# Moving the Pool engine's weight-residual splits, read-vector product and chunk-tail products onto the Vector engine

A Trainium2 kernel in raw Bass, reviewed for correctness before it was run.

## The reference

~~~python
import math
import jax, jax.numpy as jnp
from jax import lax
import numpy as np
D_MODEL = 1024
BATCH = 1
SEQ = 256
DEPTH = 1
MIX_WIDTH = D_MODEL
HEAD_DIM = 64
RWKV_WIDTH = MIX_WIDTH // 2
RWKV_HEADS = RWKV_WIDTH // HEAD_DIM
MOBA_WIDTH = MIX_WIDTH - RWKV_WIDTH
MOBA_HEADS = MOBA_WIDTH // HEAD_DIM
DECAY_LORA = 64
ICLR_LORA = 64
GATE_LORA = 128
DECAY_SCALE = math.exp(-0.5)
GN_EPS = 64e-5
MOBA_BLOCK = 256
MOBA_TOPK = 3
MOBA_Q_CHUNK = 32
MEM_LEN = 256
XATTN_HEADS = 4
XATTN_HEAD_DIM = D_MODEL // XATTN_HEADS
D_FF = 4 * D_MODEL
NORM_EPS = 1e-6
RWKV_IN = 3 * RWKV_WIDTH + DECAY_LORA + ICLR_LORA + GATE_LORA
MOBA_IN = 3 * MOBA_WIDTH
IN_WIDTH = RWKV_IN + MOBA_IN
kernel_name = "hymba_rwkv7_moba_xattn_sqrelu"
def rms_norm(x, g):
    xf = x.astype(jnp.float32)
    y = xf * lax.rsqrt(jnp.mean(xf * xf, axis=-1, keepdims=True) + NORM_EPS)
    return y * g.astype(jnp.float32)
def rwkv7_time_mix(z, mu, w0, w_up, a0, a_up, g_up, k_k, k_a, r_k, ln_w, ln_b):
    z = z.astype(jnp.float32)
    B, T, _ = z.shape
    H, N = RWKV_HEADS, HEAD_DIM
    z_prev = jnp.pad(z, ((0, 0), (1, 0), (0, 0)))[:, :-1]
    z = z + (z_prev - z) * mu
    r, k, v, wd, ad, gd = jnp.split(
        z, [RWKV_WIDTH, 2 * RWKV_WIDTH, 3 * RWKV_WIDTH,
            3 * RWKV_WIDTH + DECAY_LORA, 3 * RWKV_WIDTH + DECAY_LORA + ICLR_LORA], axis=-1)
    decay = jnp.exp(-DECAY_SCALE * jax.nn.sigmoid(w0 + jnp.tanh(wd) @ w_up))
    a = jax.nn.sigmoid(a0 + ad @ a_up)
    g = jax.nn.sigmoid(gd) @ g_up
    kk = k * k_k
    k = k * (1.0 + (a - 1.0) * k_a)
    hd = lambda t: t.reshape(B, T, H, N)
    r, k, v, decay, a, kk = hd(r), hd(k), hd(v), hd(decay), hd(a), hd(kk)
    kk = kk / jnp.maximum(jnp.sqrt(jnp.sum(kk * kk, axis=-1, keepdims=True)), 1e-12)
    def step(S, inp):
        r_t, w_t, k_t, v_t, kk_t, a_t = inp
        sa = jnp.einsum('bhvk,bhk->bhv', S, -kk_t)
        S = (S * w_t[:, :, None, :] + sa[..., None] * (kk_t * a_t)[:, :, None, :]
             + v_t[..., None] * k_t[:, :, None, :])
        y = jnp.einsum('bhvk,bhk->bhv', S, r_t)
        return S, y
    tm = lambda t: jnp.swapaxes(t, 0, 1)
    S0 = jnp.zeros((B, H, N, N), jnp.float32)
    _, ys = lax.scan(step, S0, (tm(r), tm(decay), tm(k), tm(v), tm(kk), tm(a)))
    y = tm(ys)
    m = jnp.mean(y, axis=-1, keepdims=True)
    var = jnp.mean((y - m) ** 2, axis=-1, keepdims=True)
    y = ((y - m) * lax.rsqrt(var + GN_EPS)).reshape(B, T, RWKV_WIDTH) * ln_w + ln_b
    bonus = jnp.sum(r * k * r_k, axis=-1, keepdims=True) * v
    return (y + bonus.reshape(B, T, RWKV_WIDTH)) * g
def moba_attention(q, k, v):
    B, T, _ = q.shape
    H, D, BLK, QC = MOBA_HEADS, HEAD_DIM, MOBA_BLOCK, MOBA_Q_CHUNK
    Tp = ((T + BLK - 1) // BLK) * BLK
    nb = Tp // BLK
    nc = Tp // QC
    pad = lambda t: jnp.pad(t, ((0, 0), (0, Tp - T), (0, 0))).reshape(B, Tp, H, D).transpose(0, 2, 1, 3)
    q, k, v = pad(q), pad(k), pad(v)
    kb = k.reshape(B, H, nb, BLK, D)
    vb = v.reshape(B, H, nb, BLK, D)
    kmean = jnp.mean(kb.astype(jnp.float32), axis=3)
    gate = jnp.einsum('bhtd,bhnd->bhtn', q.astype(jnp.float32), kmean)
    own = jnp.arange(Tp) // BLK
    past = jnp.arange(nb)[None, :] < own[:, None]
    gate = jnp.where(past, gate, -jnp.inf)
    n_sel = min(MOBA_TOPK, nb)
    _, idx = lax.top_k(gate, n_sel)
    valid = idx < own[None, None, :, None]
    scale = HEAD_DIM ** -0.5
    chunk = lambda t: jnp.moveaxis(t.reshape(B, H, nc, QC, *t.shape[3:]), 2, 0)
    gather = jax.vmap(jax.vmap(lambda t, i: t[i]))
    def attend(args):
        c, q_c, idx_c, val_c = args
        q0 = c * QC
        ob = q0 // BLK
        k_own = lax.dynamic_index_in_dim(kb, ob, axis=2, keepdims=False)
        v_own = lax.dynamic_index_in_dim(vb, ob, axis=2, keepdims=False)
        k_sel = gather(kb, idx_c)
        v_sel = gather(vb, idx_c)
        s_sel = jnp.einsum('bhqd,bhqnkd->bhqnk', q_c, k_sel).astype(jnp.float32) * scale
        s_sel = jnp.where(val_c[..., None], s_sel, -jnp.inf).reshape(B, H, QC, n_sel * BLK)
        s_own = jnp.einsum('bhqd,bhkd->bhqk', q_c, k_own).astype(jnp.float32) * scale
        qpos = q0 + jnp.arange(QC)
        kpos = ob * BLK + jnp.arange(BLK)
        s_own = jnp.where(kpos[None, :] <= qpos[:, None], s_own, -jnp.inf)
        p = jax.nn.softmax(jnp.concatenate([s_sel, s_own], axis=-1), axis=-1)
        p_sel = p[..., :n_sel * BLK].reshape(B, H, QC, n_sel, BLK)
        p_own = p[..., n_sel * BLK:]
        return (jnp.einsum('bhqnk,bhqnkd->bhqd', p_sel, v_sel.astype(jnp.float32))
                + jnp.einsum('bhqk,bhkd->bhqd', p_own, v_own.astype(jnp.float32)))
    outs = lax.map(attend, (jnp.arange(nc), chunk(q), chunk(idx), chunk(valid)))
    out = jnp.moveaxis(outs, 0, 2).reshape(B, H, Tp, D)[:, :, :T]
    return out.transpose(0, 2, 1, 3).reshape(B, T, MOBA_WIDTH)
def memory_cross_attention(u, m, w_q, w_kv, w_o):
    B, T, _ = u.shape
    q = (u @ w_q).reshape(B, T, XATTN_HEADS, XATTN_HEAD_DIM)
    k, v = jnp.split(m @ w_kv, 2, axis=-1)
    k = k.reshape(B, MEM_LEN, XATTN_HEADS, XATTN_HEAD_DIM)
    v = v.reshape(B, MEM_LEN, XATTN_HEADS, XATTN_HEAD_DIM)
    s = jnp.einsum('bthd,bmhd->bhtm', q, k).astype(jnp.float32) * (XATTN_HEAD_DIM ** -0.5)
    p = jax.nn.softmax(s, axis=-1)
    o = jnp.einsum('bhtm,bmhd->bthd', p, v.astype(jnp.float32)).reshape(B, T, D_MODEL)
    return o @ w_o
def setup_inputs(seed: int = 0) -> dict:
    key = jax.random.key(seed)
    ks = jax.random.split(key, 26)
    L = DEPTH
    f32 = jnp.float32
    nrm = lambda k, shape, s: jax.random.normal(k, shape, f32) * s
    return {
        "x": nrm(ks[0], (BATCH, SEQ, D_MODEL), 1.0),
        "mem": nrm(ks[1], (BATCH, MEM_LEN, D_MODEL), 1.0),
        "norm_mix": 1.0 + nrm(ks[2], (L, D_MODEL), 0.02),
        "w_in": nrm(ks[3], (L, D_MODEL, IN_WIDTH), D_MODEL ** -0.5),
        "rwkv_mu": jax.random.uniform(ks[4], (L, RWKV_IN), f32),
        "rwkv_w0": jax.random.uniform(ks[5], (L, RWKV_WIDTH), f32, -3.0, 1.0),
        "rwkv_w_up": nrm(ks[6], (L, DECAY_LORA, RWKV_WIDTH), 0.1 * DECAY_LORA ** -0.5),
        "rwkv_a0": nrm(ks[7], (L, RWKV_WIDTH), 0.1),
        "rwkv_a_up": nrm(ks[8], (L, ICLR_LORA, RWKV_WIDTH), 0.1 * ICLR_LORA ** -0.5),
        "rwkv_g_up": nrm(ks[9], (L, GATE_LORA, RWKV_WIDTH), GATE_LORA ** -0.5),
        "rwkv_k_k": 0.85 + nrm(ks[10], (L, RWKV_WIDTH), 0.02),
        "rwkv_k_a": 1.0 + nrm(ks[11], (L, RWKV_WIDTH), 0.02),
        "rwkv_r_k": nrm(ks[12], (L, RWKV_HEADS, HEAD_DIM), 0.1),
        "rwkv_ln_w": 1.0 + nrm(ks[13], (L, RWKV_WIDTH), 0.02),
        "rwkv_ln_b": nrm(ks[14], (L, RWKV_WIDTH), 0.01),
        "w_mix_out": nrm(ks[15], (L, MIX_WIDTH, D_MODEL), MIX_WIDTH ** -0.5),
        "norm_xattn": 1.0 + nrm(ks[16], (L, D_MODEL), 0.02),
        "norm_mem": 1.0 + nrm(ks[17], (L, D_MODEL), 0.02),
        "w_xq": nrm(ks[18], (L, D_MODEL, D_MODEL), D_MODEL ** -0.5),
        "w_xkv": nrm(ks[19], (L, D_MODEL, 2 * D_MODEL), D_MODEL ** -0.5),
        "w_xo": nrm(ks[20], (L, D_MODEL, D_MODEL), D_MODEL ** -0.5),
        "norm_ffn": 1.0 + nrm(ks[21], (L, D_MODEL), 0.02),
        "w_ff1": nrm(ks[22], (L, D_MODEL, D_FF), D_MODEL ** -0.5),
        "w_ff2": nrm(ks[23], (L, D_FF, D_MODEL), D_FF ** -0.5),
        "norm_final": 1.0 + nrm(ks[24], (D_MODEL,), 0.02),
    }
def reference(x, mem, norm_mix, w_in, rwkv_mu, rwkv_w0, rwkv_w_up, rwkv_a0, rwkv_a_up,
              rwkv_g_up, rwkv_k_k, rwkv_k_a, rwkv_r_k, rwkv_ln_w, rwkv_ln_b, w_mix_out,
              norm_xattn, norm_mem, w_xq, w_xkv, w_xo, norm_ffn, w_ff1, w_ff2, norm_final):
    h = x.astype(jnp.float32)
    for l in range(DEPTH):
        u = rms_norm(h, norm_mix[l])
        z = u @ w_in[l]
        y_rwkv = rwkv7_time_mix(z[..., :RWKV_IN], rwkv_mu[l], rwkv_w0[l], rwkv_w_up[l],
                                rwkv_a0[l], rwkv_a_up[l], rwkv_g_up[l], rwkv_k_k[l],
                                rwkv_k_a[l], rwkv_r_k[l], rwkv_ln_w[l], rwkv_ln_b[l])
        q, k, v = jnp.split(z[..., RWKV_IN:], 3, axis=-1)
        y_moba = moba_attention(q, k, v)
        h = h + jnp.concatenate([y_rwkv, y_moba], axis=-1) @ w_mix_out[l]
        h = h + memory_cross_attention(rms_norm(h, norm_xattn[l]), rms_norm(mem, norm_mem[l]),
                                       w_xq[l], w_xkv[l], w_xo[l])
        a = jnp.square(jax.nn.relu(rms_norm(h, norm_ffn[l]) @ w_ff1[l]))
        h = h + a @ w_ff2[l]
    return rms_norm(h, norm_final).astype(x.dtype)
_drawn_inputs = setup_inputs
def setup_inputs(seed=0):
    import zlib
    import numpy as np
    out = dict(_drawn_inputs(seed))
    spreads = {}
    factors = {'norm_mix': 3.729,
     'rwkv_w_up': 8.0,
     'rwkv_a0': 3.055,
     'rwkv_a_up': 3.557,
     'rwkv_k_k': 200.0,
     'rwkv_k_a': 6.699,
     'rwkv_ln_w': 49.143,
     'rwkv_ln_b': 172.425,
     'norm_xattn': 8.0,
     'norm_mem': 8.0,
     'norm_ffn': 16.98,
     'norm_final': 23.547}
    for name, (base, spread) in spreads.items():
        noise = np.random.default_rng([zlib.crc32(name.encode()), seed]).standard_normal(out[name].shape)
        drawn = base * np.exp(spread * noise) if base else spread * noise
        out[name] = __import__('jax').numpy.asarray(drawn.astype(out[name].dtype))
    for name, factor in factors.items():
        out[name] = (out[name] * factor).astype(out[name].dtype)
    return out
~~~

## The kernel before

This version passed the check below.

Parts that the change does not touch are left out, as marked.

~~~python
import math
from contextlib import ExitStack
import concourse.bass as bass
from concourse import mybir
D, T, M = 1024, 256, 256
KT = D // 128
RW, NH, HD = 512, 8, 64
NP = RW // 128
CH, BLK = 32, 16
NCH = T // CH
NG = 4
DECAY = math.exp(-0.5)
GN_EPS, NORM_EPS = 64e-5, 1e-6
XH, XD = 4, 256
NF = 8
NT = T // 128
NRAW, NSPLIT = 3, 3
NEG = -1e30
PARAMS = [("norm_mix", 8), ("norm_mem", 8), ("norm_xattn", 8), ("norm_ffn", 8), ("norm_final", 8),
          ("rwkv_mu", 14), ("rwkv_w0", 4), ("rwkv_a0", 4), ("rwkv_k_k", 4), ("rwkv_k_a", 4),
          ("rwkv_r_k", 4), ("rwkv_ln_w", 4), ("rwkv_ln_b", 4)]
ROW = {}
for _n, _c in PARAMS:
    ROW[_n] = sum(c for _, c in ROW.values()), _c
NROW = sum(c for _, c in PARAMS)
# ... lines 26 to 42 left out
UNITS = units()
OUTS = []
# ... lines 45 to 47 left out
OUT_OF_HALF = {_s: _o for _o, _x in enumerate(OUTS) for _s in range(_x[1], _x[2] + 1)}
FIRST = {_x[3]: _o for _o, _x in reversed(list(enumerate(OUTS)))}
KIND = {_x[3]: [_o for _o, _y in enumerate(OUTS) if _y[3] == _x[3]] for _x in OUTS}
LAST = {_x[3]: _o for _o, _x in enumerate(OUTS)}
QUARTERS = []
# ... lines 53 to 56 left out
                     ((0, 0), (2, 0), (0, 1), (1, 0), (1, 1), (2, 1), (3, 0), (3, 1))]
    elif UNITS[_u][0] in ("mv", "xv"):
        QUARTERS += [(2 * _u + _i, _p) for _p in range(2) for _i in range(2)]
    elif _u == len(UNITS) - 1:
        QUARTERS += [(2 * _u + _i, _p) for _p in range(2) for _i in range(2)]
    elif UNITS[_u][4] != 1 or _late is None:
        QUARTERS += [(2 * _u + _i, _p) for _i in range(2) for _p in range(2)]
BEGUN, DONE = {}, {}
for _q, (_s, _) in enumerate(QUARTERS):
    BEGUN.setdefault(_s, _q)
    DONE[_s] = _q
ENDS = {DONE[_x[2]]: _o for _o, _x in enumerate(OUTS)}
AFTER = {_q + 1: _o for _q, _o in ENDS.items()}
def nth(o):
    return sum(x[3] == OUTS[o][3] for x in OUTS[:o])
POOL_SPLITS = [*range(3, 12, 2), *range(21, 2 * OUTS[FIRST["mix"]][0], 2)]
def rests(s):
    pool = sum(x <= s for x in POOL_SPLITS)
    return s + 1 - pool, pool
FILL_START = 3
FILL_EARLY = 3, 2, 1, 1, 4, 1, 1, 0, 0, 1, 0, 2, 1, 2, 3, 3, 3, 2
FILL_GROUP = ((1, 1, 0, 1, 1, 1, 0, 1, 1, 1),
              (2, 1, 1, 1, 1, 1, 2, 1, 1, 1),
              (0, 0, 0, 1, 1, 1, 0, 0, 0, 0),
              (3, 0, 0, 1, 0, 1, 1, 0, 0, 1))
FILL_PHI = 1, 1
FILL_STATE = 0, 1, 2, 1, 1, 2, 1
FILL_END = 2, 1, 1, 0, 0
FILL_MIX = 1, 0, 1, 0
FILL_CROSS = (1, 3, 0, 1), (2, 1, 1, 1), (1, 2, 1, 1), (0, 1, 1, 1), (1, 1, 0, 0)
def in_order(do):
    step = [0]
    def moba():
        i, part = divmod(step[0], 3)
# ... lines 91 to 166 left out
PHASE = {_x[3]: 2 * (_x[2] + 1) for _x in OUTS}
# ... lines 168 to 194 left out
def build(nc, io, out):
    f32, f32r = mybir.dt.float32, mybir.dt.float32r
    ALU, ACT, AX = mybir.AluOpType, mybir.ActivationFunctionType, mybir.AxisListType
    ctx = ExitStack()
    with ctx:
        def sb(name, shape, dt=f32):
            return ctx.enter_context(nc.sbuf_tensor(name, shape, dt))
        def sem(name):
            return ctx.enter_context(nc.semaphore(name))
# ... lines 204 to 228 left out
        AR = sb("AR", [128, NP, NT, 2, 128])
        btok = sb("btok", [128, NT, RW])
        U = sb("U", [128, 2 * NH, 128])
        X = sb("X", [128, 4, 512])
# ... lines 233 to 252 left out
        PHI = flat(X[:, :, :])[:, 0:6 * 256].rearrange("p (c h k) -> p c h k", c=6, h=NP)
# ... lines 254 to 257 left out
        gate_up = AR[:, 0, :, :, :].rearrange("p n a t -> p (n a t)")
        xqT = zT[:, 0:8, :]
        sq_out = neu[:, :, :, :].rearrange("p a b c -> p (a b c)")[:, 0:D]
        diagonal = [x.rearrange("p (n c) -> p n c", n=NT) for x in (prob[:, 1, :], probT[:, 0, :])]
        square, square_sum = s1[:, 0:2, :], s2[:, 0:2, :]
        h_tok, ostage = xval, by_token(xkey[:, :, :])
        gain_out, hid_sq = flat(s0[:, :, :]), flat(s3[:, :, :]).rearrange("p (n c) -> p n c", n=2)
        fin = sb("fin", [128, 10])
        r_sq, sq_sum, first_sum, root = fin[:, 0:2], fin[:, 2:6], fin[:, 6:8], fin[:, 8:10]
        bank = [ctx.enter_context(nc.psum_tensor(f"bank{i}", [128, 512], f32)) for i in range(8)]
        B, dense_bank = bank[0:6], bank[6:8]
        out_acc = [[bank[2 * n + j] for j in range(2)] for n in range(NT)]
        raw_in = [sem(f"raw_in{i}") for i in range(NRAW)]
        x_in, mem_in, mix_in = [sem("x_in0"), sem("x_in1")], sem("mem_in"), sem("mix_in")
        act_sums, act_root, dve_diag, pe_spread_rms = sem("act_sums"), sem("act_root"), sem("dve_diag"), sem("pe_spread_rms")
        dve_copy, act_rest, act_factor, pool_tails, pool_R = sem("dve_copy"), sem("act_rest"), sem("act_factor"), sem("pool_tails"), sem("pool_R")
        params_in, lora_in, gate_in, out_done = sem("params_in"), sem("lora_in"), sem("gate_in"), sem("out_done")
        hi_done, lo_done, pool_lo, dense_mm, out_taken = sem("hi_done"), sem("lo_done"), sem("pool_lo"), sem("dense_mm"), sem("out_taken")
        pool_const, pool_link, act_link, dve_link = sem("pool_const"), sem("pool_link"), sem("act_link"), sem("dve_link")
        pe_params, dve_params = sem("pe_params"), sem("dve_params")
        pe_load, act_op, dve_op = sem("pe_load"), sem("act_op"), sem("dve_op")
        pe_square, pool_square = sem("pe_square"), sem("pool_square")
        act_rms, dve_rms = sem("act_rms"), sem("dve_rms")
        act_hidden, dve_hidden = sem("act_hidden"), sem("dve_hidden")
        dve_shift, act_gates, pe_lora, act_lora = sem("dve_shift"), sem("act_gates"), sem("pe_lora"), sem("act_lora")
        dve_sums, act_exp = sem("dve_sums"), sem("act_exp")
        act_kk, pe_kk, dve_kk, act_kkroot, dve_kkinv = sem("act_kk"), sem("pe_kk"), sem("dve_kk"), sem("act_kkroot"), sem("dve_kkinv")
        pe_spread, dve_kk_all, dve_A, dve_B = sem("pe_spread"), sem("dve_kk_all"), sem("dve_A"), sem("dve_B")
        dve_keys, dve_reads = sem("dve_keys"), sem("dve_reads")
        pe_bonus, dve_bonus = sem("pe_bonus"), sem("dve_bonus")
        pe_btok, act_btok, dve_ktok, pe_vtok, act_vtok = sem("pe_btok"), sem("act_btok"), sem("dve_ktok"), sem("pe_vtok"), sem("act_vtok")
        pe_mats, dve_mats, pe_nmat, dve_nmat = sem("pe_mats"), sem("dve_mats"), sem("pe_nmat"), sem("dve_nmat")
        pe_pow2, act_pow2, dve_pow2 = sem("pe_pow2"), sem("act_pow2"), sem("dve_pow2")
# ... lines 291 to 322 left out
        def tokens_of(n):
            return slice(128 * n, 128 * n + 128)
        def split_views(s):
            u, i = divmod(s, 2)
            k = 8
# ... lines 328 to 338 left out
            return {"x": 0, "mem": 4, "mix": 8, "xo": 12}[what] + j
        def load_bank(m, q):
            return B[q] if m == 0 else B[4 + q % 2]
        block = ctx.enter_context(nc.Block())
        @block.sync
        def _(sp):
            sp.dma_start(prow[0:8, :], io["norm_mix"].rearrange("l (r p) -> (l r) p", p=128)).then_inc(mix_in, 16)
            x = io["x"].rearrange("b (n p) d -> p (b n) d", p=128)
            for half in range(2):
                c = slice(512 * half, 512 * half + 512)
                sp.dma_start(stage[0][:, :, c], x[:, :, c]).then_inc(x_in[half], 16)
            def load_unit(u):
                what, src, r, c, _ = UNITS[u]
                if u >= NRAW:
                    sp.wait_ge(hi_done, 2 * (u - NRAW) + 2)
                    by_dve, by_pool = rests(2 * (u - NRAW) + 1)
                    sp.wait_ge(lo_done, by_dve)
                    if by_pool:
                        sp.wait_ge(pool_lo, by_pool)
                w = io[src].rearrange("l (k p) n -> p (l k) n", p=128)
                k, n = (4, 512) if what == "f2" else (8, 256)
                sp.dma_start(raw[:, u % NRAW, :].rearrange("p (k c) -> p k c", k=k),
                             w[:, r:r + k, c:c + n]).then_inc(raw_in[u % NRAW], 16)
            load_unit(0)
            for name, (r, c) in ROW.items():
                if name != "norm_mix":
                    v = io[name]
                    v = v.rearrange("l h d -> (l h d)") if len(v.shape) == 3 else \
                        v.rearrange("l d -> (l d)") if len(v.shape) == 2 else v
                    sp.dma_start(prow[r:r + c, :], v.rearrange("(r p) -> r p", p=128)).then_inc(params_in, 16)
            sp.dma_start(lora_up[0:64, :], io["rwkv_w_up"].rearrange("l r c -> (l r) c")).then_inc(lora_in, 16)
            sp.dma_start(lora_up[64:128, :], io["rwkv_a_up"].rearrange("l r c -> (l r) c")).then_inc(lora_in, 16)
            sp.dma_start(stage[1], io["mem"].rearrange("b (n p) d -> p (b n) d", p=128)).then_inc(mem_in, 16)
            for u in range(1, len(UNITS)):
                load_unit(u)
                if u == len(UNITS) - 8:
                    sp.wait_ge(dve_gate, 4)
                    sp.dma_start(gain_out, io["norm_final"].unsqueeze(0).to_broadcast([128, D])).then_inc(gain_in, 16)
            o = out.rearrange("b (n p) d -> p (b n) d", p=128)
            for n in range(NT):
                for j, done in enumerate((act_final, dve_final)):
                    c = slice(512 * j, 512 * j + 512)
                    sp.wait_ge(done, n + 1)
                    sp.dma_start(o[:, n, c], ostage[:, n, c]).then_inc(out_done, 16)
            sp.wait_ge(out_done, 64)
        @block.gpsimd
        def _(pool):
            n = [0]
            def link(ins):
                n[0] += 1
                ins.then_inc(pool_link, 1)
                pool.wait_ge(pool_link, n[0])
            def select(ap, pattern, base, cm, op=ALU.is_ge, fill=0.0):
                link(nc.gpsimd.affine_select(out=ap, in_=ap, compare_op=op, fill=fill, base=base,
# ... lines 393 to 395 left out
            nc.gpsimd.memset(eps[:, 0:1], NORM_EPS)
            nc.gpsimd.memset(ones[:, :], 1.0 / D).then_inc(pool_const, 1)
            for t, v in ((hblock, 1.0 / HD), (maskX, 1.0), (mask_d, 1.0), (mask_n, 1.0), (ind, 1.0), (indT, 1.0),
                         (causal, 0.0)):
# ... lines 400 to 407 left out
            select(ind[:, :, :], [[-128, NP], [HD, 8]], HD - 1, -1)
            it = indT[:, :, :].rearrange("j n (b k) -> j n b k", b=2)
            select(it, [[-2, NP], [-1, 2], [0, HD]], 0, 1, ALU.is_equal)
            for part in range(4):
                m = maskX[:, part, :]
                select(m, [[1, 128]], 0 if part % 2 else -1, -1)
                select(m.rearrange("p (c r) -> p c r", r=CH), [[-CH, 128 // CH], [0, CH]], 0, 1)
            for m, sign in ((mask_d, -1), (mask_n, 1)):
                select(m[:, :], [[-sign, 128]], -1, sign)
                mb = m[:, :].rearrange("p (c r) -> p c r", r=BLK)
                select(mb, [[-BLK, 128 // BLK], [0, BLK]], 0, 1)
                select(mb, [[BLK, 128 // BLK], [0, BLK]], BLK - 1, -1)
            link(nc.gpsimd.tensor_tensor(maskX[:, 0, :], maskX[:, 0, :], mask_d[:, :], ALU.subtract))
            nc.gpsimd.affine_select(out=causal[:, :, :], in_=causal[:, :, :], compare_op=ALU.is_ge, fill=NEG, base=0,
                                    pattern=[[128, NT], [-1, 256]], channel_multiplier=1).then_inc(pool_const, 1)
            def split_lo(s):
                pool.wait_ge(hi_done, s + 1)
                r, view = split_views(s)
                nc.gpsimd.tensor_tensor(view(w_lo), r, view(w_hi).bitcast(f32), ALU.subtract).then_inc(pool_lo, 1)
            for s in POOL_SPLITS[:5]:
                split_lo(s)
            pool.wait_ge(dve_A, 1)
            pool.wait_ge(dve_shift, 5)
            nc.gpsimd.tensor_tensor(AR[:, :, :, 1, :].rearrange("p a n t -> p (a n) t"),
                                    zT[:, 0:4, :].rearrange("p a (n t) -> p (a n) t", n=NT),
                                    s2[:, :, :].rearrange("p a (n t) -> p (a n) t", n=NT), ALU.mult).then_inc(pool_R, 1)
            pool.wait_ge(dve_keys, 1)
            at_end = pend[:, :, :].rearrange("p a c -> p (a c)").unsqueeze(2).to_broadcast([128, NP * NCH, CH])
            nc.gpsimd.tensor_tensor(s0[:, :, :].rearrange("p a (c t) -> p (a c) t", t=CH),
                                    s3[:, :, :].rearrange("p a (c t) -> p (a c) t", t=CH), at_end, ALU.mult)
            nc.gpsimd.tensor_tensor(s1[:, :, :].rearrange("p a (c t) -> p (a c) t", t=CH),
                                    s4[:, :, :].rearrange("p a (c t) -> p (a c) t", t=CH), at_end, ALU.mult)\
                .then_inc(pool_tails, 1)
            for s in POOL_SPLITS[5:]:
                split_lo(s)
            pool.wait_ge(dve_q, NG)
            pool.dma_start(gate_up, io["rwkv_g_up"].rearrange("l r c -> (l r) c")).then_inc(gate_in, 16)
            for count, what in enumerate(("mix", "xo")):
                for j in range(4):
                    pool.wait_ge(out_taken, FIRST[what] + j + 1)
                    if j == 0 and count:
                        pool.wait_ge(pe_square, 1)
                    h = hT[:, 2 * j:2 * j + 2, :]
                    if j == 0:
                        link(nc.gpsimd.tensor_tensor(square_sum, h, h, ALU.mult))
                        continue
                    link(nc.gpsimd.tensor_tensor(square, h, h, ALU.mult))
                    last = nc.gpsimd.tensor_tensor(square_sum, square_sum, square, ALU.add)
                    if j < 3:
                        link(last)
                last.then_inc(pool_square, 1)
        @block.tensor
        def _(pe):
            mm, turn_op = nc.tensor.matmul, nc.tensor.transpose
            pe.wait_ge(pool_const, 1)
            at = [0]
            def quarter(q):
                s, part = QUARTERS[q]
                what, _, r, _, _ = UNITS[s // 2]
                if q == BEGUN[s]:
                    o = OUT_OF_HALF.get(s, 0)
                    if what != "f2" and s == OUTS[o][1] and o >= 2:
                        pe.wait_ge(out_taken, o - 1)
                    pe.wait_ge(hi_done, s + 1)
                    by_dve, by_pool = rests(s)
                    if s in POOL_SPLITS:
                        pe.wait_ge(pool_lo, by_pool)
                    else:
                        pe.wait_ge(lo_done, by_dve)
                _, view = split_views(s)
                wh, wl = view(w_hi), view(w_lo)
                if what == "f2":
                    down(q, s, part, wh, wl)
                    return
                o = OUT_OF_HALF[s]
                which = 1 if what in ("xk", "xv", "xo") else 0
                opening = o - FIRST[what] <= (what in ("xo", "f1")) and s == OUTS[o][1]
                if what == "mix" and q == BEGUN[s] and s == OUTS[FIRST[what]][1]:
                    pe.wait_ge(dve_values, NH)
                b = dense_bank[o % 2]
                if what in ("mv", "xv"):
                    dst = b[:, 256 * part:256 * part + 256]
                    for k in range(4):
                        xk = 4 * (s % 2) + k
# ... lines 492 to 495 left out
                    if q == DONE[s]:
                        last.then_inc(dense_mm, 1)
                    return
                dst = b[:, (s % 2) * T:(s % 2) * T + T]
                for k in range(4 * part, 4 * part + 4):
# ... lines 501 to 505 left out
                    if opening and what in ("z", "xk", "xq", "f1") and k % 2 == 0:
                        pe.wait_ge(dve_op, op_no({"z": "x", "xk": "mem", "xq": "mix", "f1": "xo"}[what], k // 2) + 1)
                    mm(dst, wh[:, k, :], op_hi[which][:, k, :], start=first, stop=False)
                    mm(dst, wh[:, k, :], op_lo[which][:, k, :], start=False, stop=False)
                    last = mm(dst, wl[:, k, :], op_hi[which][:, k, :], start=False, stop=final)
                if q == DONE[s]:
                    last.then_inc(dense_mm, 1)
            def down(q, s, n, wh, wl):
                _, _, r, _, j = UNITS[s // 2]
# ... lines 515 to 527 left out
                elif q == DONE[s]:
                    last.then_inc(dense_mm, 1)
            def dense(n):
                for q in range(at[0], at[0] + n):
# ... lines 532 to 534 left out
            def residual(i):
                n, j = divmod(i, 2)
                if i == 0:
                    pe.wait_ge(out_taken, LAST["xo"] + 1)
                    pe.wait_ge(dve_rms, 4)
                if i >= 2:
# ... lines 541 to 544 left out
            def params(part):
# ... lines 546 to 548 left out
                else:
                    pe.wait_ge(params_in, 16 * (len(PARAMS) - 1))
                    pe.wait_ge(dve_params, 1)
                    turn_op(B[4][:, 0:NROW], prow[0:NROW, :], ident[0:NROW, 0:NROW]).then_inc(pe_params, 1)
# ... lines 553 to 605 left out
            def by_pair(banks, lhs, rhs, signal):
                for p in range(NP):
                    last = mm(B[banks[p // 2]][:, (p % 2) * T:(p % 2) * T + T], lhs(p), rhs(p), start=True, stop=True)
                last.then_inc(signal, 1)
            def key_sums():
                pe.wait_ge(pool_const, 2)
                pe.wait_ge(act_kk, 1)
                pe.wait_ge(act_lora, 1)
                head_sums(s4, pe_kk)
            def keys(step):
                if step:
                    return
                pe.wait_ge(dve_kkinv, 1)
                by_pair((1, 2), lambda p: indT[:, p, :], lambda p: hsum[:, :], pe_spread)
            def tokens():
                pe.wait_ge(pool_tails, 1)
                pe.wait_ge(dve_kk_all, 1)
                for src, b in ((s0, 0), (s1, 2)):
                    for n in range(NT):
                        for p in range(NP):
                            last = turn_op(B[b + n][:, tokens_of(p)], src[:, p, tokens_of(n)], ident[:, :])
                last.then_inc(pe_btok, 1)
            def bonus():
                pe.wait_ge(dve_shift, 7)
                pe.wait_ge(act_btok, 1)
                pe.wait_ge(dve_ktok, 1)
                for n in range(NT):
                    for p in range(NP):
                        last = turn_op(B[1 + n][:, tokens_of(p)], zT[:, 8 + p, tokens_of(n)], ident[:, :])
                last.then_inc(pe_vtok, 1)
                pe.wait_ge(dve_reads, 1)
# ... lines 637 to 746 left out
            def states_out():
                pe.wait_ge(dve_state, NCH - 2)
                for h in range(NH):
                    for c in range(1, NCH):
# ... lines 751 to 766 left out
            def scores(who, h):
                if who == "x":
                    pe.wait_ge(out_taken, FIRST["xq"] + h + 1)
                elif h == 0:
                    pe.wait_ge(out_taken, FIRST["mq"] + 4)
                no = head_no(who, h)
                if no:
# ... lines 774 to 822 left out
        def _(act):
# ... lines 824 to 875 left out
            def take(o):
                n = nth(o)
                act.wait_ge(dense_mm, OUTS[o][2] + 1)
                if n >= 2:
                    act.wait_ge(dve_hidden, n - 1)
                op(tmp[:, n % 2, :], dense_bank[o % 2][:, :], ACT.Relu).then_inc(out_taken, 1)
            def load(m, q):
                n = 4 * m + q
                if m == 0:
                    act.wait_ge(dve_copy, q + 1)
                    if q == 0:
                        act.wait_ge(dve_params, 1)
# ... lines 888 to 911 left out
            def rms(i):
# ... lines 913 to 915 left out
                act.wait_ge(pe_square, i - 1)
                act.wait_ge(out_taken, FIRST["mix"] + 4)
                op(rinv[:, 0, :], B[5][:, 0:T], ACT.Sqrt, bias=eps[:, 0:1]).then_inc(act_rms, 1)
            def gates():
                act.wait_ge(dve_shift, 1)
                op(zT[:, 13, :], zT[:, 13, :], ACT.Sigmoid)
                op(zT[0:64, 12, :], zT[0:64, 12, :], ACT.Tanh).then_inc(act_gates, 1)
            def rates():
                act.wait_ge(pe_lora, 1)
# ... lines 925 to 929 left out
            def decays():
                act.wait_ge(dve_sums, 1)
                op(s2[:, :, :], s1[:, :, :], ACT.Exp, scale=-DECAY)
                op(s0[:, :, :], s0[:, :, :], ACT.Exp, scale=-DECAY)
                op(s1[:, :, :], s1[:, :, :], ACT.Exp, scale=DECAY).then_inc(act_exp, 1)
            def key_sums():
                act.wait_ge(dve_shift, 3)
                for p in range(NP):
                    last = op(s4[:, p, :], zT[:, 4 + p, :], ACT.Square, scale=gain("rwkv_k_k", p))
# ... lines 939 to 942 left out
            def keys(step):
                if step == 2:
                    act.wait_ge(dve_A, 1)
                    for p in range(NP):
                        last = op(s0[:, p, :], s3[:, p, :], ACT.Identity, scale=gain("rwkv_k_a", p), bias=one_k_a[:, p:p + 1])
                    last.then_inc(act_factor, 1)
            def tokens():
                act.wait_ge(pe_btok, 1)
# ... lines 951 to 976 left out
            def outq(g):
                act.wait_ge(pe_outq, g + 1)
                n, p = g // 2, 2 * (g % 2)
                op(s0[:, p:p + 2, tokens_of(n)], pair(B[2][:, 0:256]), ACT.Copy).then_inc(act_out, 1)
            def phi(half):
                if half == 0:
# ... lines 983 to 989 left out
            def deviation():
                act.wait_ge(dve_center, 1)
                op(s1[:, :, :], s0[:, :, :], ACT.Square).then_inc(act_dev, 1)
                act.wait_ge(pe_var, 1)
                op(hsum[:, :], B[0][0:8, 0:T], ACT.Sqrt, scale=1.0 / HD, bias=eps[0:8, 1:2]).then_inc(act_std, 1)
            def gate():
                for b in range(2):
                    act.wait_ge(dve_gate, b + 1)
                    op(op_hi[0][:, 2 * b:2 * b + 2, :], s0[:, 2 * b:2 * b + 2, :], ACT.Copy).then_inc(act_gate, 1)
            def scores(who, h):
                act.wait_ge(dve_scores, head_no(who, h) + 1)
# ... lines 1001 to 1042 left out
        @block.vector
        def _(dve):
            tt, ts, stt, cp = (nc.vector.tensor_tensor, nc.vector.tensor_scalar,
                               nc.vector.scalar_tensor_tensor, nc.vector.tensor_copy)
            dve.wait_ge(pool_const, 1)
            at, links = [0], [0]
            def link(ins):
                links[0] += 1
                ins.then_inc(dve_link, 1)
                dve.wait_ge(dve_link, links[0])
            def split_lo(s):
                dve.wait_ge(hi_done, s + 1)
                r, view = split_views(s)
                tt(view(w_lo), r, view(w_hi).bitcast(f32), ALU.subtract).then_inc(lo_done, 1)
            def quarter(q):
                if q % 2 == 0 and q // 2 + 2 < 2 * len(UNITS) and q // 2 + 2 not in POOL_SPLITS:
                    split_lo(q // 2 + 2)
                if q in AFTER and q not in ENDS:
                    follow(AFTER[q])
                if q in ENDS:
                    if OUTS[ENDS[q]][3] != "f1":
                        take(ENDS[q], *OUTS[ENDS[q]][3:5])
            def follow(o):
                what, j = OUTS[o][3:5]
                if what == "z":
                    shift(nth(o), j)
                if what == "xo":
                    operand(what, j)
                if what == "f1":
                    hidden(nth(o))
            def dense(n):
# ... lines 1074 to 1076 left out
            def take(o, what, j):
                dve.wait_ge(dense_mm, OUTS[o][2] + 1)
                src = pair(dense_bank[o % 2][:, :])
                if what in ("mix", "xo"):
                    h = hT[:, 2 * j:2 * j + 2, :]
                    if what == "xo":
                        dve.wait_ge(pool_square, 1)
                    dve.wait_ge(out_taken, o)
                    tt(h, src, h, ALU.add).then_inc(out_taken, 1)
                    return
                n = nth(o)
                if what == "z" and n:
                    dve.wait_ge(dve_shift, n)
                if what in ("mv", "xv"):
                    values_of, m = (mval, 0) if what == "mv" else (xval, 1)
                    for n in range(NT):
                        last = ts(values_of[:, n, 256 * j:256 * j + 256], dense_bank[o % 2][:, 256 * n:256 * n + 256],
                                  row_sum[:, 2 * m + n:2 * m + n + 1], None, ALU.mult)
                    last.then_inc(out_taken, 1)
                    return
                if what in ("z", "xk", "xv"):
# ... lines 1098 to 1103 left out
                r = 1 if what in ("xk", "xv") else 0
                tt(dst, src, rinv[:, r:r + 1, :].to_broadcast([128, 2, T]), ALU.mult).then_inc(out_taken, 1)
            def shift(n, j):
                dve.wait_ge(act_rest, n + 1)
                for a in range(2):
                    t = 2 * j + a
                    last = stt(out=zT[:, t, 1:T], in0=tmp[:, 0, a * T:a * T + T - 1], scalar=gain("rwkv_mu", t),
                               in1=zT[:, t, 1:T], op0=ALU.mult, op1=ALU.add)
                last.then_inc(dve_shift, 1)
            def operand(what, j):
                dve.wait_ge(act_op, op_no(what, j) + 1)
# ... lines 1115 to 1120 left out
            def hidden(n):
                dve.wait_ge(out_taken, FIRST["f1"] + n + 1)
                sq = hid_sq[:, n % 2, :]
                link(tt(sq, tmp[:, n % 2, :], tmp[:, n % 2, :], ALU.mult))
                dve.wait_ge(act_hidden, n + 1)
                k = 4 * (n // 2 % 2) + 2 * (n % 2)
                tt(op_lo[1][:, k:k + 2, :], pair(sq), op_hi[1][:, k:k + 2, :].bitcast(f32),
                   ALU.subtract).then_inc(dve_hidden, 1)
            def params(part):
                dve.wait_ge(pe_params, part + 1)
# ... lines 1131 to 1139 left out
            def load(m, q):
                if m == 0:
                    for c in ((0, 1), (2,), (3,), ())[q]:
                        dve.wait_ge(pe_load, c + 1)
                        cp(hT[:, 2 * c:2 * c + 2, :], pair(B[c][:, :])).then_inc(dve_copy, 1)
                    dve.wait_ge(dve_copy, q + 1)
                    dve.wait_ge(dve_params, 1)
                elif q == 0:
# ... lines 1148 to 1175 left out
            def sums():
                dve.wait_ge(act_lora, 1)
                dve.wait_ge(pool_const, 2)
                link(nc.vector.tensor_tensor_scan(out=flat(s1[:, :, :]), data0=reset, data1=flat(s0[:, :, :]),
                                                  initial=0.0, op0=ALU.mult, op1=ALU.add))
                tt(s0[:, :, :], s1[:, :, :], s0[:, :, :], ALU.subtract).then_inc(dve_sums, 1)
            def key_norm():
                dve.wait_ge(pe_kk, 1)
# ... lines 1184 to 1186 left out
            def keys(step):
# ... lines 1188 to 1195 left out
                if step == 1:
                    dve.wait_ge(dve_kk_all, 1)
                    dve.wait_ge(act_exp, 1)
                    cp(pend[:, :, :], s2[:, :, CH - 1::CH])
                    stt(out=AR[:, :, :, 0, :].rearrange("p a n t -> p (a n) t"), in0=q(s4), scalar=-1.0,
                        in1=q(s0), op0=ALU.mult, op1=ALU.mult).then_inc(dve_A, 1)
                if step == 2:
                    dve.wait_ge(act_factor, 1)
                    link(tt(rate, kk, rate, ALU.mult))
                    tt(rate, rate, p_inv, ALU.mult).then_inc(dve_B, 1)
                if step == 3:
                    dve.wait_ge(dve_B, 1)
                    link(tt(kz, flat(s0[:, :, :]), kz, ALU.mult))
                    tt(kk, kz, p_inv, ALU.mult).then_inc(dve_keys, 1)
            def reads():
                dve.wait_ge(dve_shift, 5)
                dve.wait_ge(pool_R, 1)
                for p in range(NP):
                    last = stt(out=s2[:, p, :], in0=zT[:, p, :], scalar=gain("rwkv_r_k", p), in1=zT[:, 4 + p, :],
                               op0=ALU.mult, op1=ALU.mult)
                last.then_inc(dve_reads, 1)
            def bonus():
                dve.wait_ge(pe_bonus, 1)
                for a, b in ((0, 3), (2, 0)):
                    last = stt(out=s2[:, a:a + 2, :], in0=pair(B[b][:, :]), scalar=float(HD), in1=zT[:, 8 + a:10 + a, :],
                               op0=ALU.mult, op1=ALU.mult)
                last.then_inc(dve_bonus, 1)
            def tokens():
                dve.wait_ge(pe_btok, 1)
                dve.wait_ge(dve_reads, 1)
                cp(ktok[:, 0, :], B[2][:, :])
                cp(ktok[:, 1, :], B[3][:, :]).then_inc(dve_ktok, 1)
# ... lines 1228 to 1245 left out
            def pow4(g):
                dve.wait_ge(pe_pow4, g + 1)
                tt(neu[:, 4, :, :], quad(B[2][:, :]), neu[:, 4, :, :], ALU.add).then_inc(dve_pow4, 1)
            def pow8(g):
                dve.wait_ge(pe_pow8, g + 1)
                tt(neu[:, 4, :, :], quad(B[0][:, :]), neu[:, 4, :, :], ALU.add).then_inc(dve_pow8, 1)
            def sides(g):
                dve.wait_ge(pe_sides, g + 1)
                tt(neu[:, 4, :, :], quad(B[1][:, :]), neu[:, 4, :, :], ALU.add).then_inc(dve_inverse, 1)
            def solved(g):
                dve.wait_ge(pe_solved, g + 1)
                tt(U[:, 4 * g:4 * g + 4, :], quad(B[1][:, :]), neu[:, 0, :, :], ALU.add).then_inc(dve_solved, 1)
            def outq(g):
                dve.wait_ge(pe_outq, g + 1)
                n, p = g // 2, 2 * (g % 2)
                tt(s1[:, p:p + 2, tokens_of(n)], pair(B[3][:, 0:256]), AR[:, p:p + 2, n, 1, :], ALU.add).then_inc(dve_q, 1)
            def phi(half):
                if half == 0:
                    for p in range(NP):
                        ts(s2[:, p, :], s2[:, p, :], gain("rwkv_ln_b", p), None, ALU.add).then_inc(dve_ln_b, 1)
            def from_bank(b):
                return B[b][:, 0:256].rearrange("p (h v) -> p h v", h=NP)
            def psi(c):
# ... lines 1269 to 1276 left out
                else:
                    tt(s4[:, :, 0:HD], from_bank(3 - c % 2), s4[:, :, 0:HD], ALU.add).then_inc(dve_psi, 1)
            def state(c):
                dve.wait_ge(dve_psi, c + 1)
                dve.wait_ge(pe_state, c)
                tt(states[:, c, :, :], from_bank(c % 2), s4[:, :, 0:HD], ALU.add).then_inc(dve_state, 1)
            def states_out():
                dve.wait_ge(pe_states_out, 1)
# ... lines 1285 to 1298 left out
            def normalize():
# ... lines 1300 to 1304 left out
                link(last)
                tt(s0[:, :, :], s0[:, :, :], s2[:, :, :], ALU.add).then_inc(dve_norm, 1)
            def gate():
                dve.wait_ge(dve_norm, 1)
                dve.wait_ge(pe_gate, 1)
                for b in range(2):
                    y = s0[:, 2 * b:2 * b + 2, :]
                    tt(y, pair(B[(0, 3)[b]][:, :]), y, ALU.mult).then_inc(dve_gate, 1)
                for b in range(2):
                    dve.wait_ge(act_gate, b + 1)
                    tt(op_lo[0][:, 2 * b:2 * b + 2, :], s0[:, 2 * b:2 * b + 2, :],
                       op_hi[0][:, 2 * b:2 * b + 2, :].bitcast(f32), ALU.subtract).then_inc(dve_gate, 1)
            def scores(who, h):
                no = head_no(who, h)
# ... lines 1319 to 1340 left out
            def values(who, h):
                dve.wait_ge(act_values, head_no(who, h) + 1)
                if who == "m":
                    r, k = rows(h), 4 + h // 2
                    tt(op_lo[0][r, k, :], B[4][r, 0:T], op_hi[0][r, k, :].bitcast(f32), ALU.subtract).then_inc(dve_values, 1)
                else:
                    k = slice(2 * h, 2 * h + 2)
                    tt(op_lo[1][:, k, :], pair(B[4][:, :]), op_hi[1][:, k, :].bitcast(f32), ALU.subtract)\
                        .then_inc(dve_values, 1)
            def finish():
# ... lines 1351 to 1353 left out
                for i, (n, j) in enumerate(((0, 0), (1, 0), (0, 1), (1, 1))):
# ... lines 1355 to 1359 left out
                    dve.wait_ge(dve_h, i + 1)
                    tt(ostage[:, n, c], h, gain_out[:, c], ALU.mult).then_inc(dve_hgain, 1)
                    if j == 0:
                        dve.wait_ge(act_hsum, i + 1)
# ... lines 1364 to 1376 left out
INPUTS = ["x", "mem", "norm_mix", "w_in", "rwkv_mu", "rwkv_w0", "rwkv_w_up", "rwkv_a0", "rwkv_a_up", "rwkv_g_up",
          "rwkv_k_k", "rwkv_k_a", "rwkv_r_k", "rwkv_ln_w", "rwkv_ln_b", "w_mix_out", "norm_xattn", "norm_mem",
          "w_xq", "w_xkv", "w_xo", "norm_ffn", "w_ff1", "w_ff2", "norm_final"]
def kernel(**inputs):
# ... lines 1381 to 1385 left out
    for name in INPUTS:
        a = np.ascontiguousarray(inputs[name])
        arrays[f"in_{name}"] = a
        io[name] = nc.dram_tensor(f"in_{name}", a.shape, mybir.dt.from_np(a.dtype), kind="ExternalInput").ap()
    out = nc.dram_tensor("out", (1, T, D), mybir.dt.float32, kind="ExternalOutput").ap()
# ... lines 1391 to 1393 left out
~~~

## The change

The change takes the streaming elementwise work off GpSimd and gives it to the Vector engine. Every low-part weight split now runs on Vector in half order, so one counter `lo_done` replaces the pair `lo_done`/`pool_lo` and the `POOL_SPLITS`/`rests` bookkeeping goes away. The decayed read vectors in `AR[:, :, :, 1, :]` and the chunk-end products in `s0` and `s1` are computed at the head of Vector's `reads()`. New semaphores `dve_R` and `dve_tails` order them against the later overwrite of `s2` and against the PE transposes.

~~~diff
--- before.py
+++ after.py
@@ -68,12 +68,8 @@
 ENDS = {DONE[_x[2]]: _o for _o, _x in enumerate(OUTS)}
 AFTER = {_q + 1: _o for _q, _o in ENDS.items()}
 def nth(o):
     return sum(x[3] == OUTS[o][3] for x in OUTS[:o])
-POOL_SPLITS = [*range(3, 12, 2), *range(21, 2 * OUTS[FIRST["mix"]][0], 2)]
-def rests(s):
-    pool = sum(x <= s for x in POOL_SPLITS)
-    return s + 1 - pool, pool
 FILL_START = 3
 FILL_EARLY = 3, 2, 1, 1, 4, 1, 1, 0, 0, 1, 0, 2, 1, 2, 3, 3, 3, 2
 FILL_GROUP = ((1, 1, 0, 1, 1, 1, 0, 1, 1, 1),
               (2, 1, 1, 1, 1, 1, 2, 1, 1, 1),
@@ -269,11 +265,12 @@
         out_acc = [[bank[2 * n + j] for j in range(2)] for n in range(NT)]
         raw_in = [sem(f"raw_in{i}") for i in range(NRAW)]
         x_in, mem_in, mix_in = [sem("x_in0"), sem("x_in1")], sem("mem_in"), sem("mix_in")
         act_sums, act_root, dve_diag, pe_spread_rms = sem("act_sums"), sem("act_root"), sem("dve_diag"), sem("pe_spread_rms")
-        dve_copy, act_rest, act_factor, pool_tails, pool_R = sem("dve_copy"), sem("act_rest"), sem("act_factor"), sem("pool_tails"), sem("pool_R")
+        dve_copy, act_rest, act_factor, dve_tails, dve_R = (
+            sem(n) for n in ("dve_copy", "act_rest", "act_factor", "dve_tails", "dve_R"))
         params_in, lora_in, gate_in, out_done = sem("params_in"), sem("lora_in"), sem("gate_in"), sem("out_done")
-        hi_done, lo_done, pool_lo, dense_mm, out_taken = sem("hi_done"), sem("lo_done"), sem("pool_lo"), sem("dense_mm"), sem("out_taken")
+        hi_done, lo_done, dense_mm, out_taken = sem("hi_done"), sem("lo_done"), sem("dense_mm"), sem("out_taken")
         pool_const, pool_link, act_link, dve_link = sem("pool_const"), sem("pool_link"), sem("act_link"), sem("dve_link")
         pe_params, dve_params = sem("pe_params"), sem("dve_params")
         pe_load, act_op, dve_op = sem("pe_load"), sem("act_op"), sem("dve_op")
         pe_square, pool_square = sem("pe_square"), sem("pool_square")
@@ -350,12 +347,9 @@
             def load_unit(u):
                 what, src, r, c, _ = UNITS[u]
                 if u >= NRAW:
                     sp.wait_ge(hi_done, 2 * (u - NRAW) + 2)
-                    by_dve, by_pool = rests(2 * (u - NRAW) + 1)
-                    sp.wait_ge(lo_done, by_dve)
-                    if by_pool:
-                        sp.wait_ge(pool_lo, by_pool)
+                    sp.wait_ge(lo_done, 2 * (u - NRAW) + 2)
                 w = io[src].rearrange("l (k p) n -> p (l k) n", p=128)
                 k, n = (4, 512) if what == "f2" else (8, 256)
                 sp.dma_start(raw[:, u % NRAW, :].rearrange("p (k c) -> p k c", k=k),
                              w[:, r:r + k, c:c + n]).then_inc(raw_in[u % NRAW], 16)
@@ -419,28 +413,8 @@
                 select(mb, [[BLK, 128 // BLK], [0, BLK]], BLK - 1, -1)
             link(nc.gpsimd.tensor_tensor(maskX[:, 0, :], maskX[:, 0, :], mask_d[:, :], ALU.subtract))
             nc.gpsimd.affine_select(out=causal[:, :, :], in_=causal[:, :, :], compare_op=ALU.is_ge, fill=NEG, base=0,
                                     pattern=[[128, NT], [-1, 256]], channel_multiplier=1).then_inc(pool_const, 1)
-            def split_lo(s):
-                pool.wait_ge(hi_done, s + 1)
-                r, view = split_views(s)
-                nc.gpsimd.tensor_tensor(view(w_lo), r, view(w_hi).bitcast(f32), ALU.subtract).then_inc(pool_lo, 1)
-            for s in POOL_SPLITS[:5]:
-                split_lo(s)
-            pool.wait_ge(dve_A, 1)
-            pool.wait_ge(dve_shift, 5)
-            nc.gpsimd.tensor_tensor(AR[:, :, :, 1, :].rearrange("p a n t -> p (a n) t"),
-                                    zT[:, 0:4, :].rearrange("p a (n t) -> p (a n) t", n=NT),
-                                    s2[:, :, :].rearrange("p a (n t) -> p (a n) t", n=NT), ALU.mult).then_inc(pool_R, 1)
-            pool.wait_ge(dve_keys, 1)
-            at_end = pend[:, :, :].rearrange("p a c -> p (a c)").unsqueeze(2).to_broadcast([128, NP * NCH, CH])
-            nc.gpsimd.tensor_tensor(s0[:, :, :].rearrange("p a (c t) -> p (a c) t", t=CH),
-                                    s3[:, :, :].rearrange("p a (c t) -> p (a c) t", t=CH), at_end, ALU.mult)
-            nc.gpsimd.tensor_tensor(s1[:, :, :].rearrange("p a (c t) -> p (a c) t", t=CH),
-                                    s4[:, :, :].rearrange("p a (c t) -> p (a c) t", t=CH), at_end, ALU.mult)\
-                .then_inc(pool_tails, 1)
-            for s in POOL_SPLITS[5:]:
-                split_lo(s)
             pool.wait_ge(dve_q, NG)
             pool.dma_start(gate_up, io["rwkv_g_up"].rearrange("l r c -> (l r) c")).then_inc(gate_in, 16)
             for count, what in enumerate(("mix", "xo")):
                 for j in range(4):
@@ -468,13 +442,9 @@
                     o = OUT_OF_HALF.get(s, 0)
                     if what != "f2" and s == OUTS[o][1] and o >= 2:
                         pe.wait_ge(out_taken, o - 1)
                     pe.wait_ge(hi_done, s + 1)
-                    by_dve, by_pool = rests(s)
-                    if s in POOL_SPLITS:
-                        pe.wait_ge(pool_lo, by_pool)
-                    else:
-                        pe.wait_ge(lo_done, by_dve)
+                    pe.wait_ge(lo_done, s + 1)
                 _, view = split_views(s)
                 wh, wl = view(w_hi), view(w_lo)
                 if what == "f2":
                     down(q, s, part, wh, wl)
@@ -617,9 +587,9 @@
                     return
                 pe.wait_ge(dve_kkinv, 1)
                 by_pair((1, 2), lambda p: indT[:, p, :], lambda p: hsum[:, :], pe_spread)
             def tokens():
-                pe.wait_ge(pool_tails, 1)
+                pe.wait_ge(dve_tails, 1)
                 pe.wait_ge(dve_kk_all, 1)
                 for src, b in ((s0, 0), (s1, 2)):
                     for n in range(NT):
                         for p in range(NP):
@@ -1054,9 +1024,9 @@
                 dve.wait_ge(hi_done, s + 1)
                 r, view = split_views(s)
                 tt(view(w_lo), r, view(w_hi).bitcast(f32), ALU.subtract).then_inc(lo_done, 1)
             def quarter(q):
-                if q % 2 == 0 and q // 2 + 2 < 2 * len(UNITS) and q // 2 + 2 not in POOL_SPLITS:
+                if q % 2 == 0 and q // 2 + 2 < 2 * len(UNITS):
                     split_lo(q // 2 + 2)
                 if q in AFTER and q not in ENDS:
                     follow(AFTER[q])
                 if q in ENDS:
@@ -1208,9 +1178,17 @@
                     link(tt(kz, flat(s0[:, :, :]), kz, ALU.mult))
                     tt(kk, kz, p_inv, ALU.mult).then_inc(dve_keys, 1)
             def reads():
                 dve.wait_ge(dve_shift, 5)
-                dve.wait_ge(pool_R, 1)
+                q = lambda x: x.rearrange("p a (n t) -> p (a n) t", n=NT)
+                tt(AR[:, :, :, 1, :].rearrange("p a n t -> p (a n) t"), q(zT[:, 0:4, :]), q(s2[:, :, :]), ALU.mult)\
+                    .then_inc(dve_R, 1)
+                dve.wait_ge(dve_keys, 1)
+                at_end = pend[:, :, :].rearrange("p a c -> p (a c)").unsqueeze(2).to_broadcast([128, NP * NCH, CH])
+                chunks = lambda x: x[:, :, :].rearrange("p a (c t) -> p (a c) t", t=CH)
+                tt(chunks(s0), chunks(s3), at_end, ALU.mult)
+                tt(chunks(s1), chunks(s4), at_end, ALU.mult).then_inc(dve_tails, 1)
+                dve.wait_ge(dve_R, 1)
                 for p in range(NP):
                     last = stt(out=s2[:, p, :], in0=zT[:, p, :], scalar=gain("rwkv_r_k", p), in1=zT[:, 4 + p, :],
                                op0=ALU.mult, op1=ALU.mult)
                 last.then_inc(dve_reads, 1)
~~~

## The check

The check is the build for the chip, then a run in the instruction-level simulator with its race detector on. The run must end, and the outputs must be finite and agree with the reference within bounds. The ways it can end:

A. it passes
B. a data race: two accesses to the same memory (SBUF, PSUM or DRAM) that nothing orders, a PSUM bank conflict among them
C. a semaphore race: a wait that different increments can meet, or an increment or clear that is not ordered with a wait and can change what the wait sees
D. deadlock or hang: instructions wait on each other for ever, whether the build finds the cycle, the simulator stops, or the run times out
E. NaN or inf turns up in an output or on the way
F. wrong values: finite, but they differ from the reference by more than the check allows
G. a read of memory that was never written or still holds another tile's data, or an access out of bounds
H. the build refuses the kernel: no space, an operand or instruction that the hardware rules do not allow, or a check of the builder such as low-precision accumulation
I. the chip stops the program with an error

## The review, before the run

**Split counts.** `quarter(q)` now splits `q // 2 + 2` at every even `q`, so halves 2, 3, 4, … follow in order. Halves 0 and 1 must come from elsewhere on Vector, as they did before, since the old `rests(1)` was (2, 0). With one in-order producer, `lo_done >= s + 1` means half `s` and all earlier halves are split. PE waits exactly that. SP waits `2 * (u - NRAW) + 2`, which covers both halves of the unit whose `raw` slot it overwrites. For u = 4 this is 4, reached by half 3 at Vector quarter 2.

**Reuse of `w_lo`.** `split_lo` still begins with `dve.wait_ge(hi_done, s + 1)`. Pool's version relied on the same single wait, so Vector inherits the same protection against PE readers. All `w_lo` writers are now on one engine.

**Deadlock by earlier blocking.** The newly moved splits are odd halves, issued at even `q`. Assume three half slots, so hi(s) needs half s−3 finished.
- Normal order: at `q`, half q/2−1 finishes at quarter q−1.
- `mv` order: half 2u finishes at 4u+2, the same quarter where half 2u+3 is split. PE's part there needs no new Vector signal.
- The reordered eight: half b finishes at base+2, where b+3 is split. Again only PE work at or before that position is needed.

At the start, half 3 at quarter 2 needs PE quarters 0 and 1. These need the four `x` operands, which belong to `load(0, q)`. The sequence is shared by the engines, and even halves already ran under this rule.

**R product.** It reads `zT[:, 0:4]` after `dve_shift` 5, and `s2`, whose Exp is covered by the `act_exp` wait in `keys(1)`. The later overwrite of `s2` is held by `dve.wait_ge(dve_R, 1)`. PE waits `dve_reads` in `bonus()`, and that signal follows R on the same engine.

**Tails.** `dve.wait_ge(dve_keys, 1)` covers the last write of `s4` and the last read of `s1` (`p_inv`). The read of `s0` in step 3 is linked, and `s3` is covered by `dve_B`. ACT's write of `s0` is covered by `act_factor`. `pend` is written before `dve_A`, earlier than the instruction that raises `dve_keys`. The Trainium skill's VectorE page warns that the pipeline drain does not make same-engine read-after-write safe; these waits supply the needed semaphores.

**Order of `reads()`.** The new `dve_keys` wait would hang if `reads()` came before `keys(3)`. It already multiplies by the final key in `zT[:, 4 + p, :]`, which step 3 produces, so it comes after. PE `tokens()` now depends on `reads()`. Vector's own `tokens()` waits `dve_reads`, so `reads()` precedes it, and nothing inside `reads()` waits on PE. There is no cycle.

**Pool's lost waits.** Pool now goes from its constants to `pool.wait_ge(dve_q, NG)`. Vector raises `dve_q` after `pe_outq`, so the `gate_up` DMA into `AR[:, 0]` stays behind PE and Vector readers. The later squares in `s1` and `s2` are ordered by `out_taken` of the mix outputs, which follows normalization.

**Shapes and numerics.** The views are those Pool used. The merged `(a n)` and `(a c)` strides are regular, both SBUF inputs start at partition 0, and the operations are the same fp32 products and differences. Each new semaphore has one increment, and the total number of semaphores falls by one.

**Least trusted place.** The added odd splits on Vector deserve the least trust, because ACT's high-split schedule and the start of the shared sequence are not shown. A leftover use of a removed name in a hidden line would stop the build, but every visible use has been replaced.

Chances: A 86%, B 4%, C 1%, D 4%, E 0.5%, F 2%, G 0.5%, H 1.5%, I 0.5%.

Forecast: A

## The result

The version passed the check. It also gave the right result on a Trainium2 chip.

## An earlier try

An earlier version of this change failed with a data race:

~~~text
RaceCondition: Single-core race (core 0)
WRITE(s2) without proper synchronization with prior op READ(s2) which is DVE instruction #72, but this WRITE is only synchronized with DVE instructions through #68.
Prior Instruction I-5419 : DVE TensorTensor wait:S[dve_shift]>=5 out=[dt.float32@AR_set+128:[[2048, 128], [256, 8], [1, 128]]] in=[dt.float32@zT_set:[[3584, 128], [1, 1024]], dt.float32@s2_set:[[1024, 128], [1, 1024]]] op=AluOpType.mult 
Current Instruction I-5423 : DVE TensorScalarPtr out=[dt.float32@s2_set:[[1024, 128], [1, 256]]] in=[dt.float32@zT_set:[[3584, 128], [1, 256]], dt.float32@par_set+70:[[82, 128], [1, 1]], dt.float32@zT_set+1024:[[3584, 128], [1, 256]]] op0=AluOpType.mult reverse0=False op1=AluOpType.mult reverse1=False apply_transpose=False is_tensor_scalar_addr=False is_scalar_tensor_tensor=True is_tensor_tensor_scan=False negate_second_output=False 
~~~

From that version to this one:

~~~diff
--- before.py
+++ after.py
@@ -260,19 +260,20 @@
         gain_out, hid_sq = flat(s0[:, :, :]), flat(s3[:, :, :]).rearrange("p (n c) -> p n c", n=2)
         fin = sb("fin", [128, 10])
         r_sq, sq_sum, first_sum, root = fin[:, 0:2], fin[:, 2:6], fin[:, 6:8], fin[:, 8:10]
         bank = [ctx.enter_context(nc.psum_tensor(f"bank{i}", [128, 512], f32)) for i in range(8)]
         B, dense_bank = bank[0:6], bank[6:8]
         out_acc = [[bank[2 * n + j] for j in range(2)] for n in range(NT)]
         raw_in = [sem(f"raw_in{i}") for i in range(NRAW)]
         x_in, mem_in, mix_in = [sem("x_in0"), sem("x_in1")], sem("mem_in"), sem("mix_in")
         act_sums, act_root, dve_diag, pe_spread_rms = sem("act_sums"), sem("act_root"), sem("dve_diag"), sem("pe_spread_rms")
-        dve_copy, act_rest, act_factor, dve_tails = sem("dve_copy"), sem("act_rest"), sem("act_factor"), sem("dve_tails")
+        dve_copy, act_rest, act_factor, dve_tails, dve_R = (
+            sem(n) for n in ("dve_copy", "act_rest", "act_factor", "dve_tails", "dve_R"))
         params_in, lora_in, gate_in, out_done = sem("params_in"), sem("lora_in"), sem("gate_in"), sem("out_done")
         hi_done, lo_done, dense_mm, out_taken = sem("hi_done"), sem("lo_done"), sem("dense_mm"), sem("out_taken")
         pool_const, pool_link, act_link, dve_link = sem("pool_const"), sem("pool_link"), sem("act_link"), sem("dve_link")
         pe_params, dve_params = sem("pe_params"), sem("dve_params")
         pe_load, act_op, dve_op = sem("pe_load"), sem("act_op"), sem("dve_op")
         pe_square, pool_square = sem("pe_square"), sem("pool_square")
         act_rms, dve_rms = sem("act_rms"), sem("dve_rms")
         act_hidden, dve_hidden = sem("act_hidden"), sem("dve_hidden")
         dve_shift, act_gates, pe_lora, act_lora = sem("dve_shift"), sem("act_gates"), sem("pe_lora"), sem("act_lora")
@@ -1173,24 +1174,26 @@
                     link(tt(rate, kk, rate, ALU.mult))
                     tt(rate, rate, p_inv, ALU.mult).then_inc(dve_B, 1)
                 if step == 3:
                     dve.wait_ge(dve_B, 1)
                     link(tt(kz, flat(s0[:, :, :]), kz, ALU.mult))
                     tt(kk, kz, p_inv, ALU.mult).then_inc(dve_keys, 1)
             def reads():
                 dve.wait_ge(dve_shift, 5)
                 q = lambda x: x.rearrange("p a (n t) -> p (a n) t", n=NT)
-                tt(AR[:, :, :, 1, :].rearrange("p a n t -> p (a n) t"), q(zT[:, 0:4, :]), q(s2[:, :, :]), ALU.mult)
+                tt(AR[:, :, :, 1, :].rearrange("p a n t -> p (a n) t"), q(zT[:, 0:4, :]), q(s2[:, :, :]), ALU.mult)\
+                    .then_inc(dve_R, 1)
                 dve.wait_ge(dve_keys, 1)
                 at_end = pend[:, :, :].rearrange("p a c -> p (a c)").unsqueeze(2).to_broadcast([128, NP * NCH, CH])
                 chunks = lambda x: x[:, :, :].rearrange("p a (c t) -> p (a c) t", t=CH)
                 tt(chunks(s0), chunks(s3), at_end, ALU.mult)
                 tt(chunks(s1), chunks(s4), at_end, ALU.mult).then_inc(dve_tails, 1)
+                dve.wait_ge(dve_R, 1)
                 for p in range(NP):
                     last = stt(out=s2[:, p, :], in0=zT[:, p, :], scalar=gain("rwkv_r_k", p), in1=zT[:, 4 + p, :],
                                op0=ALU.mult, op1=ALU.mult)
                 last.then_inc(dve_reads, 1)
             def bonus():
                 dve.wait_ge(pe_bonus, 1)
                 for a, b in ((0, 3), (2, 0)):
                     last = stt(out=s2[:, a:a + 2, :], in0=pair(B[b][:, :]), scalar=float(HD), in1=zT[:, 8 + a:10 + a, :],
                                op0=ALU.mult, op1=ALU.mult)
~~~

## Why

**The reuse of `s2` in `reads()`.** This is the only place with a failing run behind it. The R product reads `s2` as the decay factor, and a few instructions later the `stt` loop writes `s2[:, p, :]`. Both are Vector instructions, in that order.

The race detector did not take program order between these two Vector instructions as enough. In the earlier try, the R product carried no increment, and no wait between it and the loop covered it. The report says the write was "only synchronized with DVE instructions through #68", while the reader was #72.

That version already had `dve.wait_ge(dve_keys, 1)` between the two. It did not help, because `dve_keys` is raised by `tt(kk, kz, p_inv, ALU.mult).then_inc(dve_keys, 1)`, which comes before the R product. `dve_tails` is raised after the product, but only PE is shown waiting on it.

The present version puts `.then_inc(dve_R, 1)` on the reader and `dve.wait_ge(dve_R, 1)` before the loop. The old code had the same edge across engines as `dve.wait_ge(pool_R, 1)`, so the move had to keep it under a new name. The two-hunk difference between the tries is this semaphore and nothing else, and the report disappears with it.

**Readers of `AR[:, :, :, 1, :]`.** The `dve_R` wait precedes the instruction that raises `dve_reads`. PE waits for `dve_reads` in `bonus()`, so the product is finished for the PE reads behind that wait. Vector's own later read in `outq` also comes after the passed wait.

**The tails.** They overwrite `s0` and `s1` and read `s3`, `s4` and `pend`. The read of `s0` in `keys(3)` is linked, and the last product of that step raises `dve_keys`, which the tails wait for. The old Pool code used the same single wait for the same accesses. PE's transposes of `s0` and `s1` wait on `dve_tails`, raised once by the second product. Without that increment, `pe.wait_ge(dve_tails, 1)` would never be met.

**The split counts.** Vector now splits half `q // 2 + 2` at every even `q` for which that half exists: half 2 at `q` = 0, half 3 at `q` = 2, half 4 at `q` = 4. One producer works in half order, so `lo_done >= s + 1` covers halves 0 to `s`. SP's reload of unit 4 waits for 4, which half 3 completes. Had the `POOL_SPLITS` test stayed in `quarter` while the waits became `s + 1`, half 3 would have been skipped. A count of 4 could then come only from another half, or not at all (not run).

**Pool without its old work.** Pool goes from its constants to `pool.wait_ge(dve_q, NG)`. The four increments of `dve_q` come from Vector's `outq`, behind `pe_outq`. The `gate_up` load into `AR[:, 0]` therefore still follows Vector's reads of that region in `outq` and Vector's R write; the PE readers lie in lines left out.

**Numerics.** The products and differences use the same fp32 operands as before.

**Not settled.** `NRAW, NSPLIT = 3, 3` suggests three slots for `w_lo`, but the lines that use `NSPLIT`, and those that split halves 0 and 1, are left out. The clean run shows that the added odd splits neither hang nor race; the visible lines show it only in part. No run separates the moved splits from the moved products, and nothing shows whether the change is faster.

## On a chip

This version also gave the right result on a Trainium2 chip, so the correctness a simulator pass leaves open is answered for that run. Whether the earlier try would have gone wrong on a chip is not run: the Trainium skill's page on VectorE perf modes reports stale same-engine reads after writes, whereas the detector's report concerns a write after a read.

## The review in hindsight

The forecast was right. The step that decided it is "The later overwrite of `s2` is held by `dve.wait_ge(dve_R, 1)`", and the earlier try confirms that this wait and its increment make the difference.

Two gaps remain. The review named the added odd splits as the place of least trust, while the place that had broken in the earlier try was the write over `s2` in `reads()`, to which it gave one sentence. It closed the following paragraph by citing the read-after-write warning for the tails' waits, where it fits, but the `s2` pair is a write after a read, and the review did not say that program order fails to cover that case in the detector.

The deadlock argument also rested on "Assume three half slots". The visible `NRAW, NSPLIT = 3, 3` suggests that number, though the lines that use it are left out. The review marked it as an assumption, and the clean run bears out the conclusion, not the number.

## What to carry to other kernels

When work moves from one engine onto the engine that later overwrites its input, check that the old cross-engine wait has a successor: an increment on the reader, or on something ordered after it, and a wait for that increment before the overwrite, or an explicit drain of that engine between the two. In the failing run the race detector did not count program order between two Vector instructions, although the earlier one only read the shared bytes. A wait that lies between the two in code order proves nothing about that pair unless its increment comes from the reader or from something after it.
